# A change to a kernel

A Trainium2 kernel in Tile. Each change is traced through the code before it is run; then its result is given, and at the end why.

## The inputs

From the reference program:

~~~python
D_MODEL = 2048
BATCH = 1
SEQ = 256
DEPTH = 1
GRID_W = 64
MEM_LEN = 256
ATT_HEAD_DIM = 128
ATT_WIDTH = D_MODEL // 2
ATT_HEADS = ATT_WIDTH // ATT_HEAD_DIM
ATT_KV_HEADS = 2
Q_BLOCK = 128
ROPE_THETA = 10000.0
ML_WIDTH = D_MODEL - ATT_WIDTH
ML_HEADS = 4
ML_V_DIM = ML_WIDTH // ML_HEADS
ML_QK_DIM = ML_V_DIM // 2
ML_CHUNK = 64
MIX_WIDTH = ATT_WIDTH + ML_WIDTH
IN_SPLITS = (ATT_WIDTH, ATT_KV_HEADS * ATT_HEAD_DIM, ATT_KV_HEADS * ATT_HEAD_DIM,
             ML_HEADS * ML_QK_DIM, ML_HEADS * ML_QK_DIM, ML_WIDTH, ML_WIDTH,
             2 * ML_HEADS, 2 * ML_HEADS)
IN_TOTAL = sum(IN_SPLITS)
XA_HEADS = 4
XA_HEAD_DIM = D_MODEL // XA_HEADS
PEER_HEADS = 8
PEER_NKEYS = 128
PEER_EXPERTS = PEER_NKEYS * PEER_NKEYS
PEER_TOPK = 16
PEER_QDIM = 256
PEER_BLOCK = 128
ALPHA = (2.0 * DEPTH) ** 0.25
BETA = (8.0 * DEPTH) ** -0.25
LN_EPS = 1e-5
RMS_EPS = 1e-6
kernel_name = "hybrid_attn_mlstm_peer_encoder"
_first_inputs = setup_inputs
~~~

The reference program's inputs, by name, type and shape:

~~~text
x: float32 [1, 256, 2048]
mem: float32 [1, 256, 2048]
w_in: float32 [1, 2048, 4624]
b_igate: float32 [1, 2, 4]
b_fgate: float32 [1, 2, 4]
att_q_norm: float32 [1, 128]
att_k_norm: float32 [1, 128]
ml_norm: float32 [1, 1024]
w_out: float32 [1, 2048, 2048]
ln1_g: float32 [1, 2048]
ln1_b: float32 [1, 2048]
xa_wq: float32 [1, 2048, 2048]
xa_wk: float32 [1, 2048, 2048]
xa_wv: float32 [1, 2048, 2048]
xa_wo: float32 [1, 2048, 2048]
ln2_g: float32 [1, 2048]
ln2_b: float32 [1, 2048]
peer_wq: float32 [1, 2048, 2048]
peer_subkeys: float32 [1, 8, 2, 128, 128]
peer_u: float32 [1, 16384, 2048]
peer_v: float32 [1, 16384, 2048]
ln3_g: float32 [1, 2048]
ln3_b: float32 [1, 2048]
~~~

## The kernel

This version passes the check below. Parts that the changes do not touch are left out, as marked.

~~~python
# ... lines 1 to 4 stand in the diff
from concourse import mybir
from concourse.masks import make_identity
F32 = mybir.dt.float32
F32R = mybir.dt.float32r
U32 = mybir.dt.uint32
AF = mybir.ActivationFunctionType
ALU = mybir.AluOpType
AX = mybir.AxisListType
P = 128
T = 256
NT = 2
D = 2048
KT = D // P
ALPHA = 2.0 ** 0.25
LN_EPS = 1e-5
RMS_EPS = 1e-6
# ... lines 21 to 27 stand in the diff
         dbg=None, nq=NQ):
    nc = tc.nc
    V, S, G, PE = nc.vector, nc.scalar, nc.gpsimd, nc.tensor
    dbg = dbg or {}
    def dump(name, ap):
        if name in dbg:
            nc.sync.dma_start(dbg[name], ap)
    ctx = ExitStack()
    def pool(name, bufs=1, space=None, stack=ctx):
        kw = {"space": space} if space is not None else {}
        return stack.enter_context(tc.tile_pool(name=name, bufs=bufs, **kw))
# ... lines 39 to 48 left out
    dram = pool("dram", 1, bass.MemoryType.DRAM)
    def tp_tile(name):
        return ps_tp.tile([P, 512], F32, name=name, tag="tp")
    def ms_tile(name):
        return ps_ms.tile([P, 512], F32, name=name, tag="ms")
    def pj_tile(name):
        return ps_pj.tile([P, 512], F32, name=name, tag="pj")
    def raw_tile(name):
        return raw_p.tile([P, 2048], F32, name=name, tag="raw")
    ident = cp.tile([P, P], F32, name="ident")
    make_identity(nc, ident)
    iota = cp.tile([P, P], F32, name="iota")
    G.iota(iota, [[1, P]], channel_multiplier=0, allow_small_or_imprecise_dtypes=True)
    eps_c = cp.tile([P, 2], F32, name="eps_c")
    G.memset(eps_c[:, 0:1], RMS_EPS)
    G.memset(eps_c[:, 1:2], LN_EPS)
    def copy_on(eng, dst, src):
        if eng == 0:
            S.copy(dst, src)
        else:
            V.tensor_copy(dst, src)
    def split(hi, lo, src):
        S.copy(hi, src)
        V.tensor_tensor(lo, src, hi.bitcast(F32), ALU.subtract)
    def rsqrt(dst, src, scale, eps_ap, tmp_pool, n, nm):
        v = tmp_pool.tile([P, n], F32, name=f"rsv_{nm}", tag=f"rsv{n}")
        t = tmp_pool.tile([P, n], F32, name=f"rst_{nm}", tag=f"rst{n}")
        V.tensor_scalar(v, src, scale, eps_ap, ALU.mult, ALU.add)
        S.activation(t, v, AF.Ln)
        S.activation(dst, t, AF.Exp, scale=-0.5)
        V.tensor_tensor(t, dst, dst, ALU.mult)
        V.tensor_tensor(t, t, v, ALU.mult)
        V.tensor_scalar(t, t, -0.5, 1.5, ALU.mult, ALU.add)
        V.tensor_tensor(dst, dst, t, ALU.mult)
# ... lines 83 to 85 left out
    def op_chunk(op, src, kg, nm):
        xs = raw_tile(f"{nm}s{kg}")[:, :1024].rearrange("p (k t) -> p k t", k=4)
        nc.sync.dma_start(xs, src[kg])
        hv, lv = op[0][:, kg * 4:kg * 4 + 4, :], op[1][:, kg * 4:kg * 4 + 4, :]
        split(hv, lv, xs)
    def proj_gen(op, w, width, nm, consumer, ps_tile=None, before=None):
        ps = [(ps_tile or pj_tile)(f"{nm}_ps{t}") for t in range(NT)]
        for kg in range(4):
            if before is not None:
                before(kg)
            raw = raw_tile(f"{nm}_r{kg}").rearrange("p (k c) -> p k c", k=4)[:, :, :width]
            nc.sync.dma_start(raw, w[kg])
            for k2 in range(2):
                hi = hi_p.tile([P, 1024], F32R, name=f"{nm}_h{kg}{k2}", tag="hi")
                lo = lo_p.tile([P, 1024], F32R, name=f"{nm}_l{kg}{k2}", tag="lo")
                hv = hi.rearrange("p (k c) -> p k c", k=2)[:, :, :width]
                lv = lo.rearrange("p (k c) -> p k c", k=2)[:, :, :width]
                split(hv, lv, raw[:, 2 * k2:2 * k2 + 2, :])
                for kk in range(2):
                    k = kg * 4 + k2 * 2 + kk
                    st, sp = k == 0, k == KT - 1
                    for t in range(NT):
                        s = slice(t * P, (t + 1) * P)
                        PE.matmul(ps[t][:, :width], op[0][:, k, s], hv[:, kk, :], start=st, stop=False)
                        PE.matmul(ps[t][:, :width], op[1][:, k, s], hv[:, kk, :], start=False, stop=False)
# ... lines 111 to 122 stand in the diff
    opA_p = pool("opA", 1, None, st1)
    st2 = ExitStack()
    ap_ = pool("attn", 1, None, st2)
    ap2 = pool("attn2", 2, None, st2)
    xop = new_op(opA_p, "xT")
    csr = raw_tile("csr")
# ... lines 129 to 132 left out
    nc.scalar.dma_start(grow[:, 0, :], att_q_norm.to_broadcast([P, P]))
    nc.scalar.dma_start(grow[:, 1, :], att_k_norm.to_broadcast([P, P]))
    bgate = ap_.tile([P, 16], F32, name="bgate")
    nc.scalar.dma_start(bgate[:, 0:8], b_igate.rearrange("o a b -> o (a b)").to_broadcast([P, 8]))
    nc.scalar.dma_start(bgate[:, 8:16], b_fgate.rearrange("o a b -> o (a b)").to_broadcast([P, 8]))
    tabc = ap_.tile([P, 2, NT, P], F32, name="tabc")
    tabs = ap_.tile([P, 2, NT, P], F32, name="tabs")
    for w_ in range(2):
        V.tensor_tensor(tabc[:, w_], cs[:, 0], grow[:, w_].unsqueeze(1).to_broadcast([P, NT, P]), ALU.mult)
        for hf in range(2):
            dst = tabs[:, w_].rearrange("p n (g h f) -> p n g h f", g=2, h=2)
            sn = cs[:, 1].rearrange("p n (g h f) -> p n g h f", g=2, h=2)
            gr = grow[:, w_].rearrange("p (g h f) -> p g h f", g=2, h=2)
            for n in range(NT):
                V.tensor_tensor(dst[:, n, :, hf, :], sn[:, n, :, hf, :], gr[:, :, 1 - hf, :], ALU.mult)
# ... lines 148 to 152 left out
    so = ap_.tile([P, NT, 1024], F32, name="so")
    gt = ap_.tile([P, NT, 16], F32, name="gt")
    G.memset(mva[:, :, :, 256:257], 1.0)
    def to_hA(c0):
        def f(ps):
            for t in range(NT):
                copy_on(t, hA[:, t, c0:c0 + 512], ps[t])
        return f
    def softmax_rows(sp, p, nblk, scale, nm):
        mx = ap2x.tile([P, nblk], F32, name=f"mx{nm}", tag=f"mx{nblk}")
        ls = ap2x.tile([P, nblk], F32, name=f"ls{nm}", tag=f"ls{nblk}")
        V.tensor_reduce(mx, sp, AX.X, ALU.max)
        V.tensor_scalar(mx, mx, -scale, None, ALU.mult)
        for j in range(nblk):
            S.activation(p[:, j, :], sp[:, j, :], AF.Exp, bias=mx[:, j:j + 1], scale=scale,
                         accum_out=ls[:, j:j + 1])
        V.reciprocal(ls, ls)
        for j in range(nblk):
            V.tensor_scalar(p[:, j, :], p[:, j, :], ls[:, j:j + 1], None, ALU.mult)
    ap2x = ap2
    def rope():
        ss = ap_.tile([P, NT, 10], F32, name="ss")
        for tt in range(NT):
            for h in range(10):
# ... lines 177 to 182 stand in the diff
        for tt in range(NT):
            for h0, nh, w_ in ((8, 2, 1), (0, 4, 0), (4, 4, 0)):
                qv = hA[:, tt, h0 * P:(h0 + nh) * P].rearrange("p (h f) -> p h f", h=nh)
                V.tensor_tensor(qv, qv, rs[:, tt, h0:h0 + nh].unsqueeze(2).to_broadcast([P, nh, P]), ALU.mult)
                t1 = ap2.tile([P, 4, P], F32, name=f"rt1_{tt}{h0}", tag="rt1", bufs=1)[:, :nh]
                t2 = ap2.tile([P, 4, P], F32, name=f"rt2_{tt}{h0}", tag="rt2")[:, :nh]
                q6 = qv.rearrange("p h (g a f) -> p h g a f", g=2, a=2)
                t6 = t2.rearrange("p h (g a f) -> p h g a f", g=2, a=2)
                s6 = tabs[:, w_, tt].rearrange("p (g a f) -> p g a f", g=2, a=2)
                for g_ in range(2):
                    for hf in range(2):
                        G.tensor_tensor(t6[:, :, g_, hf, :], q6[:, :, g_, 1 - hf, :],
# ... lines 195 to 200 stand in the diff
            tp = tp_tile(nm)
            for j in range(2):
                for tt in range(NT):
                    PE.transpose(tp[:, j * T + tt * P:j * T + (tt + 1) * P],
# ... lines 205 to 215 stand in the diff
                for j in range(2):
                    PE.matmul(sp[:, j * T:(j + 1) * T], qT[:, j, tt * P:(tt + 1) * P], kT[:, kv, :],
                              start=True, stop=True)
# ... lines 219 to 224 stand in the diff
                for sc in range(2):
                    for tt in range(NT):
                        PE.transpose(tp[:, sc * T + tt * P:sc * T + (tt + 1) * P],
                                     pts[tt][:, j, sc * P:(sc + 1) * P], ident)
                pT = ap2.tile([P, 2, T], F32, name=f"gpT{hp}{j}", tag="pT")
                copy_on(j, pT.rearrange("p a b -> p (a b)"), tp)
# ... lines 231 to 236 stand in the diff
    def mgates():
        V.tensor_tensor(gt, gt, bgate.unsqueeze(1).to_broadcast([P, NT, 16]), ALU.add)
        az = ap_.tile([P, NT, 8], F32, name="az")
        zf = gt[:, :, 8:16]
        S.activation(az, zf, AF.Abs)
        S.activation(az, az, AF.Exp, scale=-1.0)
        S.activation(az, az, AF.Ln, bias=1.0)
        V.scalar_tensor_tensor(zf, zf, 0.0, az, ALU.min, ALU.subtract)
        rows = raw_tile("gate_rows")
        li, lf, b = (rows[:4, i * 512:(i + 1) * 512].rearrange("p (a b) -> p a b", a=2) for i in range(3))
        zz = rows[:4, 1536:1536 + T]
        for dst, c0 in ((li, 0), (lf, 8)):
            tp = tp_tile(f"gtp{c0}")
            for d in range(2):
                for tt in range(NT):
                    PE.transpose(tp[:4, d * T + tt * P:d * T + (tt + 1) * P],
                                 gt[:, tt, c0 + 4 * d:c0 + 4 * d + 4], ident)
            V.tensor_copy(dst.rearrange("p a b -> p (a b)"), tp[:4, :])
# ... lines 255 to 260 stand in the diff
            V.tensor_tensor_scan(dr(b, d), dr(lf, d), zz, 0.0, ALU.add, ALU.add)
        V.tensor_tensor(li, li, b, ALU.subtract)
        for d in range(2):
            V.tensor_tensor_scan(dr(nM, d), dr(li, d), dr(li, d), 0.0, ALU.max, ALU.max)
# ... lines 265 to 270 stand in the diff
            for d in range(2):
                for tt in range(NT):
                    o = ((q * 2 + d) * NT + tt) * 4
                    PE.transpose(tp[:, o:o + 4], src[:, d, tt * P:(tt + 1) * P], ident[:4, :4])
        V.tensor_copy(col.rearrange("p a b c d -> p (a b c d)"), tp[:, :32])
        sel = ap_.tile([4, 4, P], F32, name="sel")
        V.tensor_copy(sel, ident[:4, :4].unsqueeze(2).to_broadcast([4, 4, P]))
        msk = ap_.tile([P, 2, P], F32, name="msk")
        G.memset(msk, 0.0)
        G.affine_select(msk[:, 0, :], msk[:, 0, :], pattern=[[1, P]], compare_op=ALU.is_ge, fill=NEG,
                        base=0, channel_multiplier=-1)
        G.affine_select(msk[:, 1, :], msk[:, 1, :], pattern=[[-1, P]], compare_op=ALU.is_ge, fill=NEG,
                        base=0, channel_multiplier=1)
# ... lines 284 to 289 stand in the diff
        tp = tp_tile(f"mqkp{h}")
        for tt in range(NT):
            PE.transpose(tp[:, tt * P:(tt + 1) * P], hA[:, tt, 1536 + h * P:1536 + (h + 1) * P], ident)
            PE.transpose(tp[:, T + tt * P:T + (tt + 1) * P], mk[:, tt, h * P:(h + 1) * P], ident)
        S.copy(qkT.rearrange("p a b -> p (a b)"), tp)
        sT = ms_tile(f"msT{h}")
        for st in range(2):
            PE.matmul(sT[:, st * T:(st + 1) * T], qkT[:, 1, st * P:(st + 1) * P], qkT[:, 0, :],
# ... lines 298 to 303 stand in the diff
            PE.matmul(bc[:, :T], sel[:, h, :], nM[:, d, :], start=True, stop=True)
            dd = ap2.tile([P, 3, P], F32, name=f"mD{h}{d}", tag="mD")
            V.tensor_tensor(dd[:, 0:2, :], bc[:, :T].rearrange("p (a b) -> p a b", a=2),
                            msk[:, d, :].unsqueeze(1).to_broadcast([P, 2, P]), ALU.add)
            for st in range(2):
                S.activation(dd[:, st, :], dd[:, st, :], AF.Exp, bias=col[:, 0, d, st, h:h + 1])
            so_, to_ = (0, 1) if d == 0 else (1, 0)
            S.activation(dd[:, 2, :], bc[:, to_ * P:(to_ + 1) * P], AF.Exp, bias=col[:, 0, d, so_, h:h + 1])
            for st in range(2):
# ... lines 313 to 318 stand in the diff
                o = ms_tile(f"mo{h}{tt}{d}")
                off = (d == 0 and tt == 1) or (d == 1 and tt == 0)
                PE.matmul(o[:, :257], W[d][:, tt, :], mva[:, tt, h, :], start=True, stop=not off)
                if off:
                    PE.matmul(o[:, :257], W[d][:, 2, :], mva[:, 1 - tt, h, :], start=False, stop=True)
                r = ap2.tile([P, 1], F32, name=f"mr{h}{tt}{d}", tag=f"mr{d}")
                V.tensor_tensor(r, o[:, 256:257], col[:, 1, d, tt, h:h + 1], ALU.max)
                V.scalar_tensor_tensor(r, o[:, 256:257], -1.0, r, ALU.mult, ALU.max)
                V.reciprocal(r, r)
                hv = hm[:, tt, h * 256:(h + 1) * 256]
                if d == 0:
                    S.activation(hv, o[:, :256], AF.Copy, scale=r)
                else:
# ... lines 332 to 337 stand in the diff
        rsqrt(rs.rearrange("p a b -> p (a b)"), mss.rearrange("p a b -> p (a b)"),
              1.0 / 256, eps_c[:, 0:1], ap_, 8, "ml")
        for tt in range(NT):
            for h in range(4):
                c = slice(h * 256, (h + 1) * 256)
                V.scalar_tensor_tensor(hm[:, tt, c], hm[:, tt, c], rs[:, tt, h:h + 1], so[:, tt, c],
                                       ALU.mult, ALU.mult)
        for kp in range(4):
            tp = tp_tile(f"mltp{kp}")
            for j in range(2):
                for tt in range(NT):
                    k = kp * 2 + j
                    PE.transpose(tp[:, j * T + tt * P:j * T + (tt + 1) * P], hm[:, tt, k * P:(k + 1) * P], ident)
            sl = slice(8 + kp * 2, 10 + kp * 2)
            split(mixop[0][:, sl, :], mixop[1][:, sl, :], tp.rearrange("p (a b) -> p a b", a=2))
    mlrow = raw_tile("mlrow")
    def sig(dst, src):
# ... lines 355 to 361 stand in the diff
        for t in range(NT):
            copy_on(t, mk[:, t, :], ps[t])
    def c_mv(h0):
        def f(ps):
            for t in range(NT):
                copy_on(t, mva[:, t, h0:h0 + 2, 0:256], ps[t].rearrange("p (a b) -> p a b", a=2))
        return f
# ... lines 369 to 375 stand in the diff
    def c_mo(c0, w):
        def f(ps):
            for t in range(NT):
                sig(so[:, t, c0:c0 + w], ps[t][:, :w])
# ... lines 380 to 402 stand in the diff
    st2.close()
    st2 = ExitStack()
    cr_ = pool("cross", 1, None, st2)
    cr2 = pool("cross2", 2, None, st2)
    ap2x = cr2
    res = acc_p.tile([P, NT, D], F32, name="res1", tag="acc")
    for tt in range(NT):
        nc.sync.dma_start(res[:, tt, :], x[0, tt * P:(tt + 1) * P, :])
    def add_res(bn, blk):
        def f(ps):
            c = slice(blk * 512, (blk + 1) * 512)
            for t in range(NT):
                V.scalar_tensor_tensor(res[:, t, c], res[:, t, c], ALPHA, ps[t], ALU.mult, ALU.add)
                V.bn_stats(bn[:, t, blk, :], res[:, t, c])
        return f
    def ln_stats(bn, nm, pl):
# ... lines 419 to 424 left out
        V.scalar_tensor_tensor(nb, mv[:, :, 0], -1.0, rs, ALU.mult, ALU.mult)
        return rs, nb, mv
    def ln_to_op(op, bn, li_, nm, pl, pl2):
        rs, nb, mv = ln_stats(bn, nm, pl)
        for blk in range(4):
            c = slice(blk * 512, (blk + 1) * 512)
            S.activation(res[:, 0, c], res[:, 0, c], AF.Identity, bias=nb[:, 0:1], scale=rs[:, 0:1])
            V.tensor_scalar(res[:, 1, c], res[:, 1, c], rs[:, 1:2], nb[:, 1:2], ALU.mult, ALU.add)
            for kp in range(2):
                tp = tp_tile(f"{nm}tp{blk}{kp}")
                tm = pl2.tile([P, 2, T], F32, name=f"{nm}tm{blk}{kp}", tag="lntm")
                k0 = blk * 4 + kp * 2
                for j in range(2):
                    for tt in range(NT):
                        PE.transpose(tp[:, j * T + tt * P:j * T + (tt + 1) * P],
                                     res[:, tt, (k0 + j) * P:(k0 + j + 1) * P], ident)
                for j in range(2):
                    V.tensor_scalar(tm[:, j, :], tp[:, j * T:(j + 1) * T],
                                    lnc[:, 2 * li_, k0 + j:k0 + j + 1], lnc[:, 2 * li_ + 1, k0 + j:k0 + j + 1],
                                    ALU.mult, ALU.add)
                hv, lv = op[0][:, k0:k0 + 2, :], op[1][:, k0:k0 + 2, :]
                S.copy(hv, tm)
                V.tensor_tensor(lv, tm, hv.bitcast(F32), ALU.subtract)
    def ln_res(g_row, b_row, nm):
        gr = raw_tile(f"{nm}g")
        br = raw_tile(f"{nm}b")
        nc.sync.dma_start(gr, g_row.to_broadcast([P, D]))
        nc.sync.dma_start(br, b_row.to_broadcast([P, D]))
        for t in range(NT):
            G.tensor_tensor(res[:, t, :], res[:, t, :], gr, ALU.mult)
            G.tensor_tensor(res[:, t, :], res[:, t, :], br, ALU.add)
    bn1 = cr_.tile([P, NT, 4, 6], F32, name="bn1")
    for blk in range(4):
        proj(mixop, w_out[blk], 512, f"wo{blk}", add_res(bn1, blk))
# ... lines 459 to 461 left out
    for kg in range(4):
        op_chunk(mop, memT, kg, "m")
    ckT = cr_.tile([P, KT, T], F32, name="ckT")
    cv = cr_.tile([P, NT, D], F32, name="cv")
    def block_T(dst, ps, nm):
        kb = cr2.tile([P, NT, 512], F32, name=f"kb{nm}", tag="kb")
        for t in range(NT):
            copy_on(t, kb[:, t, :], ps[t])
        for kp in range(2):
            tp = tp_tile(f"{nm}btp{kp}")
            for j in range(2):
                for tt in range(NT):
                    PE.transpose(tp[:, j * T + tt * P:j * T + (tt + 1) * P],
                                 kb[:, tt, (kp * 2 + j) * P:(kp * 2 + j + 1) * P], ident)
            copy_on(kp, dst[:, kp * 2:kp * 2 + 2, :], tp.rearrange("p (a b) -> p a b", a=2))
    for blk in range(4):
        proj(mop, xa_wk[blk], 512, f"wk{blk}",
             lambda ps, blk=blk: block_T(ckT[:, blk * 4:blk * 4 + 4, :], ps, f"k{blk}"))
    def c_v(blk):
        def f(ps):
            for t in range(NT):
                copy_on(t, cv[:, t, blk * 512:(blk + 1) * 512], ps[t])
        return f
    for blk in range(4):
        proj(mop, xa_wv[blk], 512, f"wv{blk}", c_v(blk))
    ln_res(ln1_g, ln1_b, "l1r")
    oop = new_op(opA_p, "oT")
    def cross_head(h):
        def f(ps):
            qT = cr2.tile([P, 4, T], F32, name=f"cqT{h}", tag="cqT")
            block_T(qT, ps, f"q{h}")
            sp = ms_tile(f"csp{h}")
            for tt in range(NT):
                for k in range(4):
                    PE.matmul(sp[:, tt * T:(tt + 1) * T], qT[:, k, tt * P:(tt + 1) * P], ckT[:, h * 4 + k, :],
# ... lines 497 to 499 left out
            tp = tp_tile(f"cpt{h}")
            for sc in range(2):
                for tt in range(NT):
                    PE.transpose(tp[:, sc * T + tt * P:sc * T + (tt + 1) * P],
                                 p[:, tt, sc * P:(sc + 1) * P], ident)
            pT = cr2.tile([P, 2, T], F32, name=f"cpT{h}", tag="cpT")
            S.copy(pT.rearrange("p a b -> p (a b)"), tp)
            for kp in range(2):
                o = ms_tile(f"co{h}{kp}")
                for j in range(2):
                    c0 = h * 512 + (kp * 2 + j) * P
                    for sc in range(2):
                        PE.matmul(o[:, j * T:(j + 1) * T], cv[:, sc, c0:c0 + P], pT[:, sc, :],
# ... lines 513 to 516 left out
    for h in range(4):
        proj(x1op, xa_wq[h], 512, f"wq{h}", cross_head(h))
    bn2 = cr_.tile([P, NT, 4, 6], F32, name="bn2")
    for blk in range(4):
        proj(oop, xa_wo[blk], 512, f"wx{blk}", add_res(bn2, blk))
    x2op = new_op(opB_p, "x2T")
    ln_to_op(x2op, bn2, 1, "l2", cr_, cr2)
    dump("x2_h", x2op[0].bitcast(F32))
    dump("x2_l", x2op[1].bitcast(F32))
    st2.close()
    st1.close()
# ... lines 528 to 554 stand in the diff
                    for tt in range(NT):
                        PE.transpose(tp[:, j * T + tt * P:j * T + (tt + 1) * P],
                                     qb[:, tt, (kp * 2 + j) * P:(kp * 2 + j + 1) * P], ident)
                copy_on(0, qT[:, kp * 2:kp * 2 + 2, :], tp.rearrange("p (a b) -> p a b", a=2))
            for tt in range(NT):
                sp = ms_tile(f"pss{blk}{tt}")
                for j in range(4):
                    PE.matmul(sp[:, j * P:(j + 1) * P], qT[:, j, tt * P:(tt + 1) * P], skT[:, blk * 4 + j, :],
# ... lines 563 to 574 stand in the diff
        def done(h):
            g = ghp.tile([P, NT, 512], F32, name=f"gh{q}", tag="gh")
# ... lines 577 to 609 stand in the diff
                for j in range(2):
                    ev = eq[:, j * 16:(j + 1) * 16, :]
# ... lines 612 to 654 stand in the diff
    atp = pool("at", 2, None, stV)
    Gt = {}
# ... lines 657 to 663 stand in the diff
        ah = aop.tile([P, 4, T], F32R, name=f"ah{q}", tag="ah")
        al = aop.tile([P, 4, T], F32R, name=f"al{q}", tag="al")
        for b in range(2):
            tp = tp_tile(f"ta{q}_{b}")
            for a in range(2):
                for t in range(NT):
                    PE.transpose(tp[:, a * T + t * P:a * T + (t + 1) * P],
                                 ghs[q][:, t, (2 * b + a) * P:(2 * b + a + 1) * P], ident)
# ... lines 672 to 679 stand in the diff
            V.tensor_tensor(al[:, sl, :], at, ah[:, sl, :].bitcast(F32), ALU.subtract)
# ... lines 681 to 687 stand in the diff
            nc.sync.dma_start(v, peer_v[q, half, ip])
            for ii in range(2):
                a = ip * 2 + ii
                vh = hi_p.tile([P, 1024], F32R, name=f"vh{q}{half}{a}", tag="hi")
                vl = lo_p.tile([P, 1024], F32R, name=f"vl{q}{half}{a}", tag="lo")
                S.copy(vh, v[:, ii, :])
                V.tensor_tensor(vl, v[:, ii, :], vh.bitcast(F32), ALU.subtract)
                st, sp = a == 0, a == 3
                for t in range(NT):
                    s = slice(t * P, (t + 1) * P)
                    for c in range(2):
                        dd = slice(c * 512, (c + 1) * 512)
                        PE.matmul(o[t][c], ah[:, a, s], vh[:, dd], start=st, stop=False)
                        PE.matmul(o[t][c], al[:, a, s], vh[:, dd], start=False, stop=False)
                for t in range(NT):
                    s = slice(t * P, (t + 1) * P)
                    for c in range(2):
                        dd = slice(c * 512, (c + 1) * 512)
                        PE.matmul(o[t][c], ah[:, a, s], vl[:, dd], start=False, stop=sp)
        for t in range(NT):
            for c in range(2):
                dd = slice(half * 1024 + c * 512, half * 1024 + (c + 1) * 512)
                if q == 0:
# ... lines 711 to 716 stand in the diff
        Agen(q)
# ... lines 718 to 726 stand in the diff
    nc.sync.dma_start(gr, ln3_g.to_broadcast([P, D]))
    nc.sync.dma_start(br, ln3_b.to_broadcast([P, D]))
    for blk in range(4):
        c = slice(blk * 512, (blk + 1) * 512)
# ... lines 731 to 737 stand in the diff
    ctx.close()
_OUTS = [((1, 256, 2048), 'float32')]
def _rope_tables():
    import numpy as np
    t = np.arange(256)
    inv = (np.float32(10000.0) ** (-np.arange(32, dtype=np.float32) / np.float32(32))).astype(np.float32)
# ... lines 744 to 748 left out
def _layout(inputs):
    import numpy as np
# ... lines 751 to 755 left out
    r = {"x": a["x"], "xT": cols(a["x"]), "memT": cols(a["mem"]),
         "w_inA": blocks(a["w_in"][0][:, :4096], 512), "w_inB": blocks(a["w_in"][0][:, 4096:], 264)}
    for n in ("b_igate", "b_fgate", "att_q_norm", "att_k_norm", "ml_norm"):
# ... lines 759 to 767 left out
    r["peer_wq"] = blocks(a["peer_wq"][0], 512)
    r["subkeysT"] = a["peer_subkeys"][0].reshape(16, P, P).transpose(2, 0, 1)
    r["peer_uT"] = a["peer_u"][0].reshape(NQ, 512, 4, 4, P).transpose(0, 2, 4, 3, 1)
# ... lines 771 to 775 left out
def kernel(**inputs):
    import numpy as _np
    import concourse.bacc as _bacc
    import concourse.tile as _tile
    from concourse import mybir as _mybir
    from concourse.bass_utils import run_bass_kernel_spmd as _run
    nc = _bacc.Bacc("TRN2", target_bir_lowering=False, num_devices=1)
    arrays, args = {}, []
    for name, a in _layout(inputs).items():
        arrays[f"in_{name}_dram"] = a
        args.append(nc.dram_tensor(f"in_{name}_dram", a.shape, _mybir.dt.from_np(a.dtype), kind="ExternalInput").ap())
    for i, (shape, dtype) in enumerate(_OUTS):
        dt = _mybir.dt.from_np(_np.dtype(dtype))
        args.append(nc.dram_tensor(f"out_{i}_dram", shape, dt, kind="ExternalOutput").ap())
# ... lines 790 to 794 left out
~~~

## The check

Each version is built for the chip and then run in the instruction-level simulator with its race detector on. The run must end, and the outputs must be finite and agree with the reference within bounds. A version can fail by a data race, a semaphore race, a deadlock, NaN or inf, wrong values, a read of memory that it has not written, or a refusal by the build. The simulator fills memory that was never written with NaN and refuses most reads of bytes that still belong to an earlier tile. Tile gives a tile its slot at its first write; tiles of one tag take their slots in the order in which the code first writes them, while other ready work may be reordered; a deadlock over slots is found when the kernel is built.

## Change 1, to the kernel above

~~~diff
--- before.py
+++ after.py
@@ -1,4 +1,5 @@
 import math
+from collections import deque
 from contextlib import ExitStack
 import concourse.bass as bass
 import concourse.tile as tile
@@ -21,7 +22,7 @@
 NEG = -1.0e30
 HEADS = 8
 NQ = 32
-LEAD = 10
+LEAD = 12
 def body(tc, x, xT, memT, w_inA, w_inB, b_igate, b_fgate, att_q_norm, att_k_norm, ml_norm, w_out,
          ln1_g, ln1_b, xa_wq, xa_wk, xa_wv, xa_wo, ln2_g, ln2_b, lncol,
          peer_wq, subkeysT, peer_uT, peer_v, ln3_g, ln3_b, cos_t, sin_t, out,
@@ -111,12 +112,19 @@
                     for t in range(NT):
                         s = slice(t * P, (t + 1) * P)
                         PE.matmul(ps[t][:, :width], op[0][:, k, s], lv[:, kk, :], start=False, stop=sp)
-            if kg == 1:
-                yield
-        consumer(ps)
-    def proj(*a, **k):
+            if kg == 3:
+                consumer(ps)
+            yield
+    side = deque()
+    def step(n):
+        while n > 0 and side:
+            if next(side[0], "end") == "end":
+                side.popleft()
+            else:
+                n -= 1
+    def proj(*a, n=0, **k):
         for _ in proj_gen(*a, **k):
-            pass
+            step(n)
     lnc = cp.tile([P, 4, KT], F32, name="lnc")
     nc.scalar.dma_start(lnc, lncol)
     st1 = ExitStack()
@@ -177,6 +185,7 @@
                 scr = ap2.tile([P, 256], F32, name=f"sq{tt}{h}", tag="sq")
                 S.activation(scr[:, :P], hA[:, tt, h * P:(h + 1) * P], AF.Square,
                              accum_out=ss[:, tt, h:h + 1])
+            yield
         rs = ap_.tile([P, NT, 10], F32, name="rs")
         rsqrt(rs.rearrange("p a b -> p (a b)"), ss.rearrange("p a b -> p (a b)"),
               1.0 / P, eps_c[:, 0:1], ap_, 20, "qk")
@@ -195,6 +204,7 @@
                                         s6[:, g_, hf, :].unsqueeze(1).to_broadcast([P, nh, 32]), ALU.mult)
                 V.tensor_tensor(t1, qv, tabc[:, w_, tt].unsqueeze(1).to_broadcast([P, nh, P]), ALU.mult)
                 V.tensor_tensor(qv, t1, t2, ALU.add)
+                yield
     def gqa():
         kT = ap_.tile([P, 2, T], F32, name="kT")
         def heads_T(dst, h0, nm):
@@ -205,11 +215,13 @@
                                  hA[:, tt, (h0 + j) * P:(h0 + j + 1) * P], ident)
             V.tensor_copy(dst.rearrange("p a b -> p (a b)"), tp)
         heads_T(kT, 8, "kTtp")
+        yield
         scale = P ** -0.5
         for hp in range(4):
             kv = hp // 2
             qT = ap2.tile([P, 2, T], F32, name=f"qT{hp}", tag="qT")
             heads_T(qT, hp * 2, f"qTtp{hp}")
+            yield
             pts = []
             for tt in range(NT):
                 sp = ms_tile(f"gsp{hp}{tt}")
@@ -219,6 +231,7 @@
                 p = ap2.tile([P, 2, T], F32, name=f"gp{hp}{tt}", tag=f"gp{tt}", bufs=1)
                 softmax_rows(sp.rearrange("p (a b) -> p a b", a=2), p, 2, scale, f"g{hp}{tt}")
                 pts.append(p)
+                yield
             o = ms_tile(f"go{hp}")
             for j in range(2):
                 tp = tp_tile(f"gpt{hp}{j}")
@@ -231,6 +244,7 @@
                 for sc in range(2):
                     PE.matmul(o[:, j * T:(j + 1) * T], hA[:, sc, 1280 + kv * P:1280 + (kv + 1) * P],
                               pT[:, sc, :], start=sc == 0, stop=sc == 1)
+                yield
             split(mixop[0][:, hp * 2:hp * 2 + 2, :], mixop[1][:, hp * 2:hp * 2 + 2, :],
                      o.rearrange("p (a b) -> p a b", a=2))
     ml = {}
@@ -255,6 +269,7 @@
         nM = ap_.tile([4, 2, T], F32, name="nM")
         eg = lf
         G.memset(zz, 0.0)
+        yield
         def dr(a, d):
             return a[:, d, :] if d == 0 else a[:, d, ::-1]
         for d in range(2):
@@ -265,6 +280,7 @@
         V.tensor_tensor(eg, b, nM, ALU.add)
         S.activation(eg.rearrange("p a b -> p (a b)"), eg.rearrange("p a b -> p (a b)"), AF.Exp, scale=-1.0)
         V.tensor_scalar(nM, nM, -1.0, None, ALU.mult)
+        yield
         col = ap_.tile([P, 2, 2, NT, 4], F32, name="gcol")
         tp = tp_tile("gcoltp")
         for q, src in ((0, li), (1, eg)):
@@ -284,6 +300,7 @@
         ml.update(nM=nM, col=col, sel=sel, msk=msk)
         mss = ap_.tile([P, NT, 4], F32, name="mss")
         ml.update(hm=hm, mss=mss)
+        yield
     def mlstm(h):
         nM, col, sel, msk, hm, mss = (ml[k] for k in ("nM", "col", "sel", "msk", "hm", "mss"))
         qkT = ap2.tile([P, 2, T], F32, name=f"mqkT{h}", tag="mqkT")
@@ -298,6 +315,7 @@
                       start=True, stop=True)
         sS = ap2.tile([P, 2, T], F32, name=f"msS{h}", tag="msS", bufs=1)
         S.activation(sS.rearrange("p a b -> p (a b)"), sT, AF.Copy, scale=P ** -0.5)
+        yield
         W = []
         for d in range(2):
             bc = tp_tile(f"mbc{h}{d}")
@@ -313,6 +331,7 @@
                 V.tensor_tensor(dd[:, st, :], sS[:, st, st * P:(st + 1) * P], dd[:, st, :], ALU.mult)
             V.tensor_tensor(dd[:, 2, :], sS[:, so_, to_ * P:(to_ + 1) * P], dd[:, 2, :], ALU.mult)
             W.append(dd)
+            yield
         for tt in range(NT):
             ps = []
             for d in range(2):
@@ -332,6 +351,7 @@
                     V.scalar_tensor_tensor(hv, o[:, :256], r, hv, ALU.mult, ALU.add)
             scr = ap2.tile([P, 256], F32, name=f"msq{h}{tt}", tag="sq")
             S.activation(scr, hv, AF.Square, accum_out=mss[:, tt, h:h + 1])
+            yield
     def mlstm_out():
         hm, mss = ml["hm"], ml["mss"]
         rs = ap_.tile([P, NT, 4], F32, name="mrs")
@@ -355,7 +375,7 @@
         S.activation(dst, src, AF.Exp, scale=-1.0)
     def sig2(c):
         for tt in range(NT):
-            G.tensor_scalar(so[:, tt, c], so[:, tt, c], 1.0, None, ALU.add)
+            V.tensor_scalar(so[:, tt, c], so[:, tt, c], 1.0, None, ALU.add)
             V.reciprocal(so[:, tt, c], so[:, tt, c])
             G.tensor_tensor(so[:, tt, c], so[:, tt, c], mlrow[:, c], ALU.mult)
     def c_mk(ps):
@@ -369,7 +389,7 @@
     def c_g(ps):
         for t in range(NT):
             V.tensor_copy(gt[:, t, :], ps[t][:, 248:264])
-        mgates()
+        side.append(mgates())
         for t in range(NT):
             sig(so[:, t, 776:1024], ps[t][:, 0:248])
         sig2(slice(776, 1024))
@@ -380,23 +400,24 @@
             sig2(slice(c0, c0 + w))
         return f
     xchunk = lambda kg: op_chunk(xop, xT, kg, "x")
-    proj(xop, w_inA[2], 512, "p2", to_hA(1024), before=xchunk)
+    proj(xop, w_inB[1], 264, "pg", c_g, before=xchunk)
     nc.scalar.dma_start(mlrow[:, :1024], ml_norm.to_broadcast([P, 1024]))
-    proj(xop, w_inA[0], 512, "p0", to_hA(0))
-    proj(xop, w_inA[1], 512, "p1", to_hA(512))
-    rope()
-    proj(xop, w_inB[1], 264, "pg", c_g)
-    gqa()
-    proj(xop, w_inA[3], 512, "p3", to_hA(1536))
-    proj(xop, w_inA[4], 512, "p4", c_mk)
-    proj(xop, w_inA[5], 512, "p5", c_mv(0))
-    mlstm(0)
-    mlstm(1)
-    proj(xop, w_inA[6], 512, "p6", c_mv(2))
-    mlstm(2)
-    mlstm(3)
-    proj(xop, w_inA[7], 512, "p7", c_mo(0, 512))
-    proj(xop, w_inB[0], 264, "p8", c_mo(512, 264))
+    proj(xop, w_inA[2], 512, "p2", to_hA(1024), n=1)
+    proj(xop, w_inA[0], 512, "p0", to_hA(0), n=1)
+    proj(xop, w_inA[1], 512, "p1", to_hA(512), n=1)
+    side.append(rope())
+    side.append(gqa())
+    proj(xop, w_inA[3], 512, "p3", to_hA(1536), n=2)
+    proj(xop, w_inA[4], 512, "p4", c_mk, n=2)
+    proj(xop, w_inA[5], 512, "p5", c_mv(0), n=2)
+    side.append(mlstm(0))
+    side.append(mlstm(1))
+    proj(xop, w_inA[6], 512, "p6", c_mv(2), n=3)
+    side.append(mlstm(2))
+    side.append(mlstm(3))
+    proj(xop, w_inA[7], 512, "p7", c_mo(0, 512), n=4)
+    proj(xop, w_inB[0], 264, "p8", c_mo(512, 264), n=4)
+    step(1000)
     mlstm_out()
     dump("att_h", mixop[0].bitcast(F32))
     dump("att_l", mixop[1].bitcast(F32))
@@ -528,27 +549,35 @@
     stU = ExitStack()
     ghp = pool("gh", min(LEAD, nq), None, stU)
     sm_ = pool("small", 1, None, stU)
-    gd = dram.tile([P, 8, P, 32], F32, name="gate_dram")
+    gd = dram.tile([P, 16, P, 16], F32, name="gate_dram")
     stA = ExitStack()
     ta = pool("topA", 1, None, stA)
     ta2 = pool("topA2", 2, None, stA)
+    toh = pool("toh", 6, None, stA)
     skT = ta.tile([P, 16, P], F32, name="skT")
     nc.sync.dma_start(skT, subkeysT)
-    slT = sm_.tile([P, 3, T], F32, name="slT")
-    tvs = [sm_.tile([P, 16, 16], F32, name=f"tv{t}") for t in range(NT)]
-    tis = [sm_.tile([P, 16, 16], U32, name=f"ti{t}") for t in range(NT)]
+    slT = ta.tile([P, 3, T], F32, name="slT")
+    tvs = [ta.tile([P, 16, 16], F32, name=f"tv{t}") for t in range(NT)]
+    tis = [ta.tile([P, 16, 16], U32, name=f"ti{t}") for t in range(NT)]
     def top16(vals, idx, src, scratch):
         V.max(vals[:, 0:8], src)
         V.max_index(idx[:, 0:8], vals[:, 0:8], src)
         V.match_replace(scratch, vals[:, 0:8], src, -3.0e38)
         V.max(vals[:, 8:16], scratch)
         V.max_index(idx[:, 8:16], vals[:, 8:16], scratch)
+    def topk1(blk, tt, sS):
+        for j in range(4):
+            scr = ta2.tile([P, P], F32, name=f"scr{blk}{tt}{j}", tag="scr")
+            top16(tvs[tt][:, blk * 4 + j, :], tis[tt][:, blk * 4 + j, :], sS[:, j, :], scr)
+            if j % 2:
+                yield
     def c_pq(blk):
         def f(ps):
-            qb = ta.tile([P, NT, 512], F32, name=f"pqb{blk}", tag="pqb")
+            qbT = raw_tile(f"pqb{blk}")
+            qb = qbT[:, :1024].rearrange("p (n c) -> p n c", n=NT)
             for t in range(NT):
                 copy_on(t, qb[:, t, :], ps[t])
-            qT = ta.tile([P, 4, T], F32, name=f"pqT{blk}", tag="pqT")
+            qT = qbT[:, 1024:].rearrange("p (k t) -> p k t", k=4)
             for kp in range(2):
                 tp = tp_tile(f"pqtp{blk}{kp}")
                 for j in range(2):
@@ -563,12 +592,10 @@
                               start=True, stop=True)
                 sS = ta2.tile([P, 4, P], F32, name=f"psS{blk}{tt}", tag="psS")
                 S.copy(sS.rearrange("p a b -> p (a b)"), sp)
-                for j in range(4):
-                    scr = ta2.tile([P, P], F32, name=f"scr{blk}{tt}{j}", tag="scr")
-                    top16(tvs[tt][:, blk * 4 + j, :], tis[tt][:, blk * 4 + j, :], sS[:, j, :], scr)
+                side.append(topk1(blk, tt, sS))
         return f
     for blk in range(4):
-        proj(x2op, peer_wq[blk], 512, f"pq{blk}", c_pq(blk))
+        proj(x2op, peer_wq[blk], 512, f"pq{blk}", c_pq(blk), n=1)
     ln_res(ln2_g, ln2_b, "l2r")
     ghs = {}
     def Ugen(q):
@@ -577,33 +604,29 @@
             for t in range(NT):
                 S.activation(g[:, t, :], h[t], AF.Gelu)
             ghs[q] = g
-        return proj_gen(x2op, peer_uT[q], 512, f"u{q}", done, ps_tile=ms_tile)
-    for q in range(min(LEAD, nq)):
-        for _ in Ugen(q):
-            pass
-    iF = [sm_.tile([P, HEADS, 16], F32, name=f"iF{t}") for t in range(NT)]
-    jF = [sm_.tile([P, HEADS, 16], F32, name=f"jF{t}") for t in range(NT)]
-    bS = [sm_.tile([P, HEADS, 16], F32, name=f"bS{t}") for t in range(NT)]
-    for tt in range(NT):
+        return proj_gen(x2op, peer_uT[q], 512, f"u{q}", done, ps_tile=pj_tile if q < LEAD else ms_tile)
+    def topk2(tt):
+        iF, jF, bS = (ta2.tile([P, HEADS, 16], F32, name=f"{n}{tt}", tag=n) for n in ("iF", "jF", "bS"))
         tf = ta2.tile([P, 16, 16], F32, name=f"tf{tt}", tag="tf")
         V.tensor_copy(tf, tis[tt])
+        tvv = tvs[tt].rearrange("p (h c) a -> p h c a", c=2)
+        tff = tf.rearrange("p (h c) a -> p h c a", c=2)
         for hp in range(4):
             cand = ta2.tile([P, 2, 16, 16], F32, name=f"cand{tt}{hp}", tag="cand")
-            tvv = tvs[tt].rearrange("p (h c) a -> p h c a", c=2)
-            tff = tf.rearrange("p (h c) a -> p h c a", c=2)
             pos = ta2.tile([P, 2, 16], U32, name=f"pos{tt}{hp}", tag="pos")
             for j in range(2):
                 h = hp * 2 + j
                 V.tensor_tensor(cand[:, j], tvv[:, h, 0, :].unsqueeze(2).to_broadcast([P, 16, 16]),
                                 tvv[:, h, 1, :].unsqueeze(1).to_broadcast([P, 16, 16]), ALU.add)
                 scr = ta2.tile([P, 256], F32, name=f"scc{tt}{h}", tag="scc")
-                top16(bS[tt][:, h, :], pos[:, j, :], cand[:, j].rearrange("p a b -> p (a b)"), scr)
+                top16(bS[:, h, :], pos[:, j, :], cand[:, j].rearrange("p a b -> p (a b)"), scr)
+                yield
             ab = ta2.tile([P, 2, 2, 16], U32, name=f"ab{tt}{hp}", tag="ab")
             V.tensor_scalar(ab[:, 0], pos, 4, None, ALU.logical_shift_right)
             V.tensor_scalar(ab[:, 1], pos, 15, None, ALU.bitwise_and)
             abf = ta2.tile([P, 2, 2, 16], F32, name=f"abf{tt}{hp}", tag="abf")
             V.tensor_copy(abf, ab)
-            for c, dst in ((0, iF[tt]), (1, jF[tt])):
+            for c, dst in ((0, iF), (1, jF)):
                 eq = ta2.tile([P, 32, 16], F32, name=f"eq{tt}{hp}{c}", tag="eq")
                 V.tensor_tensor(eq, abf[:, c].rearrange("p h k -> p (h k)").unsqueeze(2).to_broadcast([P, 32, 16]),
                                 iota[:, :16].unsqueeze(1).to_broadcast([P, 32, 16]), ALU.is_equal)
@@ -612,43 +635,50 @@
                     G.tensor_tensor(ev, ev, tff[:, hp * 2 + j, c, :].unsqueeze(1).to_broadcast([P, 16, 16]),
                                     ALU.mult)
                 V.tensor_reduce(dst[:, hp * 2:hp * 2 + 2, :].rearrange("p h k -> p (h k)"), eq, AX.X, ALU.add)
+            yield
         mxs = ta2.tile([P, HEADS], F32, name=f"mxs{tt}", tag="mxs")
-        V.tensor_copy(mxs, bS[tt][:, :, 0])
-        V.tensor_tensor(bS[tt], bS[tt], mxs.unsqueeze(2).to_broadcast([P, HEADS, 16]), ALU.subtract)
-        S.activation(bS[tt], bS[tt], AF.Exp)
-        V.tensor_reduce(mxs, bS[tt], AX.X, ALU.add)
+        V.tensor_copy(mxs, bS[:, :, 0])
+        V.tensor_tensor(bS, bS, mxs.unsqueeze(2).to_broadcast([P, HEADS, 16]), ALU.subtract)
+        S.activation(bS, bS, AF.Exp)
+        V.tensor_reduce(mxs, bS, AX.X, ALU.add)
         V.reciprocal(mxs, mxs)
-        V.tensor_tensor(bS[tt], bS[tt], mxs.unsqueeze(2).to_broadcast([P, HEADS, 16]), ALU.mult)
+        V.tensor_tensor(bS, bS, mxs.unsqueeze(2).to_broadcast([P, HEADS, 16]), ALU.mult)
         tp = tp_tile(f"sltp{tt}")
-        for i, src in enumerate((iF[tt], jF[tt], bS[tt])):
+        for i, src in enumerate((iF, jF, bS)):
             PE.transpose(tp[:, i * P:(i + 1) * P], src.rearrange("p h k -> p (h k)"), ident)
         V.tensor_copy(slT[:, :, tt * P:(tt + 1) * P], tp[:, :3 * P].rearrange("p (a b) -> p a b", a=3))
+        V.tensor_scalar(niT[:, tt * P:(tt + 1) * P], slT[:, 0, tt * P:(tt + 1) * P], -1.0, None, ALU.mult)
+        yield
+    niT = ta.tile([P, T], F32, name="niT")
+    def gates(tt):
+        for tch in range(tt * 8, tt * 8 + 8):
+            stg = raw_tile(f"stg{tch}").rearrange("p (i t) -> p i t", i=P)
+            for t4 in range(4):
+                gp = ms_tile(f"gp{tch}_{t4}")
+                for t1 in range(4):
+                    t = tch * 16 + t4 * 4 + t1
+                    ohj = toh.tile([P, P], F32, name=f"ohj{t}", tag="ohj")
+                    ohi = toh.tile([P, P], F32, name=f"ohi{t}", tag="ohi")
+                    V.tensor_scalar(ohj, iota, slT[:, 1, t:t + 1], slT[:, 2, t:t + 1], ALU.is_equal, ALU.mult)
+                    if t1 % 2:
+                        S.activation(ohi, iota, AF.Abs, bias=niT[:, t:t + 1])
+                        S.activation(ohi, ohi, AF.Relu, bias=1.0, scale=-1.0)
+                    else:
+                        V.tensor_scalar(ohi, iota, slT[:, 0, t:t + 1], None, ALU.is_equal)
+                    PE.matmul(gp[:, t1 * P:(t1 + 1) * P], ohj, ohi, start=True, stop=True)
+                S.copy(stg[:, :, t4 * 4:(t4 + 1) * 4].rearrange("p i t -> p t i"),
+                       gp.rearrange("p (t i) -> p t i", t=4))
+                yield
+            nc.sync.dma_start(gd[:, tch], stg)
+    for tt in range(NT):
+        side.append(topk2(tt))
+        side.append(gates(tt))
+    for q in range(min(LEAD, nq)):
+        for _ in Ugen(q):
+            step(2)
+    step(1000)
     dump("slT", slT)
     stA.close()
-    stB = ExitStack()
-    tb = pool("topB", 2, None, stB)
-    toh = pool("toh", 6, None, stB)
-    niT = tb.tile([P, T], F32, name="niT", bufs=1)
-    V.tensor_scalar(niT, slT[:, 0, :], -1.0, None, ALU.mult)
-    for tch in range(8):
-        stg = tb.tile([P, P, 32], F32, name=f"stg{tch}", tag="stg")
-        for t4 in range(8):
-            gp = pj_tile(f"gp{tch}_{t4}")
-            for t1 in range(4):
-                t = tch * 32 + t4 * 4 + t1
-                ohj = toh.tile([P, P], F32, name=f"ohj{t}", tag="ohj")
-                ohi = toh.tile([P, P], F32, name=f"ohi{t}", tag="ohi")
-                V.tensor_scalar(ohj, iota, slT[:, 1, t:t + 1], slT[:, 2, t:t + 1], ALU.is_equal, ALU.mult)
-                if t1 % 2:
-                    S.activation(ohi, iota, AF.Abs, bias=niT[:, t:t + 1])
-                    S.activation(ohi, ohi, AF.Relu, bias=1.0, scale=-1.0)
-                else:
-                    V.tensor_scalar(ohi, iota, slT[:, 0, t:t + 1], None, ALU.is_equal)
-                PE.matmul(gp[:, t1 * P:(t1 + 1) * P], ohj, ohi, start=True, stop=True)
-            S.copy(stg[:, :, t4 * 4:(t4 + 1) * 4].rearrange("p i t -> p t i"),
-                   gp.rearrange("p (t i) -> p t i", t=4))
-        nc.sync.dma_start(gd[:, tch], stg)
-    stB.close()
     stV = ExitStack()
     gp_ = pool("gate", 2, None, stV)
     aop = pool("aop", 2, None, stV)
@@ -657,7 +687,7 @@
     am = {}
     def Agen(q):
         if q % 2 == 0:
-            gg = gp_.tile([P, 8, 8, 32], F32, name=f"G{q}", tag="G")
+            gg = gp_.tile([P, 16, 8, 16], F32, name=f"G{q}", tag="G")
             nc.sync.dma_start(gg, gd[:, :, q * 4:q * 4 + 8, :])
             Gt[0] = gg
         gg = Gt[0]
@@ -672,8 +702,8 @@
             at = atp.tile([P, 2, T], F32, name=f"at{q}_{b}", tag="at")
             i0 = (q % 2) * 4 + 2 * b
             for a in range(2):
-                V.tensor_tensor(at[:, a, :].rearrange("p (c t) -> p c t", c=8),
-                                tp[:, a * T:(a + 1) * T].rearrange("p (c t) -> p c t", c=8),
+                V.tensor_tensor(at[:, a, :].rearrange("p (c t) -> p c t", c=16),
+                                tp[:, a * T:(a + 1) * T].rearrange("p (c t) -> p c t", c=16),
                                 gg[:, :, i0 + a, :], ALU.mult)
             sl = slice(2 * b, 2 * b + 2)
             S.copy(ah[:, sl, :], at)
@@ -681,7 +711,8 @@
         am[q] = (ah, al)
         ghs.pop(q)
     def Vhalf(q, half):
-        o = [[pj_tile(f"o{t}{c}_{q}{half}") for c in range(2)] for t in range(NT)]
+        free = q >= nq - LEAD and half == 1
+        o = [[(ms_tile if free and t == 0 else pj_tile)(f"o{t}{c}_{q}{half}") for c in range(2)] for t in range(NT)]
         ah, al = am[q]
         for ip in range(2):
             v = raw_tile(f"v{q}_{half}_{ip}").rearrange("p (i d) -> p i d", i=2)
@@ -711,6 +742,8 @@
                     V.scalar_tensor_tensor(res[:, t, dd], res[:, t, dd], ALPHA, o[t][c], ALU.mult, ALU.add)
                 else:
                     V.tensor_tensor(res[:, t, dd], res[:, t, dd], o[t][c], ALU.add)
+                if q == nq - 1:
+                    V.bn_stats(bn3[:, t, half * 2 + c, :], res[:, t, dd])
     bn3 = sm_.tile([P, NT, 4, 6], F32, name="bn3")
     for q in range(nq):
         ug = Ugen(q + LEAD) if q + LEAD < nq else iter(())
@@ -718,9 +751,7 @@
         for half in range(2):
             Vhalf(q, half)
             next(ug, None)
-    for blk in range(4):
-        for t in range(NT):
-            V.bn_stats(bn3[:, t, blk, :], res[:, t, blk * 512:(blk + 1) * 512])
+            next(ug, None)
     rs, nb, mv = ln_stats(bn3, "l3", sm_)
     gr = raw_tile("l3g")
     br = raw_tile("l3b")
@@ -731,7 +762,7 @@
         for t in range(NT):
             S.activation(res[:, t, c], res[:, t, c], AF.Identity, bias=nb[:, t:t + 1], scale=rs[:, t:t + 1])
             V.tensor_tensor(res[:, t, c], res[:, t, c], gr[:, c], ALU.mult)
-            G.tensor_tensor(res[:, t, c], res[:, t, c], br[:, c], ALU.add)
+            (G if t else V).tensor_tensor(res[:, t, c], res[:, t, c], br[:, c], ALU.add)
             nc.sync.dma_start(out[0, t * P:(t + 1) * P, c], res[:, t, c])
     stV.close()
     stU.close()
~~~

### Trace

1. The hunks, in order.
- The imports gain `deque`. `LEAD` goes 10 -> 12, which alters the `gh` pool depth and the prefill trips.
- `proj_gen` yields after every kg and calls `consumer(ps)` at kg 3. `side`, `step` and `proj(n=)` are new.
- `rope`, `gqa`, `mgates` and `mlstm` gain yields. They touch tags `sq`, `qT`, `gp*`, `ms`, `tp`, `mD` and the raw tile `gate_rows`.
- `sig2` moves its add from G to V on `so`. `c_g` appends `mgates()` to `side`.
- The projection order changes. `pg` with `c_g` comes first, then the `mlrow` DMA, then p2, p0, p1, and the side work is interleaved.
- `gd` and `stg` change from 8 chunks of 32 tokens to 16 of 16. `stg`, `qb` and `qT` move to the raw tag. `slT`, `tvs` and `tis` move to `ta`, and `toh` moves to `stA`.
- `topk1`, `topk2` and `gates` become generators. Prefill U products use `pj`, gate matmuls use `ms`.
- `G` and `at` views use 16. `Vhalf` takes `ms` for t=0 late on. `bn_stats` for LN3 moves into `Vhalf`, a second `next(ug)` is added, and one final add goes to V.

2. `proj_gen` trips. kg 0, 1, 2 each yield with no consumer. At kg 3 the last matmuls have `sp` true at k = 15, then `consumer(ps)` runs, then it yields. `proj` exhausts the generator, so each consumer runs once. In the V loop each q makes 2 x 2 = 4 calls of `next(ug, None)`. The fourth call runs kg 3 and `done`, so `ghs[q+12]` exists by the end of trip q. The last trip with a `ug` is q = 19, giving q+12 = 31. Every chunk is produced.

3. `step` counting. An ended generator is popped without lowering n, and order is FIFO. `mgates` has three yields. It is appended in the kg 3 consumer of pg, where n = 0 gives no step. In p2 with n=1, its first three resumes reach the third yield, after `ml.update(hm=hm, mss=mss)`. The fourth resume pops it. `mlstm` therefore finds its keys in `ml`.

4. Do rope and gqa see complete hA columns? `side.append(rope())` follows p2, p0 and p1, so columns 0:1536 are written. p3 writes 1536:2048, which is disjoint. Rope yields 2 + 6 = 8 times and gqa 1 + 4*5 = 21 times, 29 in all. p3, p4 and p5 give 3*4*2 = 24 steps, so gqa spills into p6, but FIFO keeps it ahead of `mlstm(0)`. `mk` comes from p4 and `mva` heads 0, 1 from p5, both before that append. Heads 2, 3 are appended after p6. The closing line is `step(1000)` before `mlstm_out()`.

5. Now the moved `pg` and everything its consumer reads. `c_g` does `V.tensor_copy(gt[:, t, :], ps[t][:, 248:264])`; gt is an output, fine. It then does `sig(so[:, t, 776:1024], ps[t][:, 0:248])`, which writes `so` from PSUM, also fine. Then `sig2(slice(776, 1024))` runs. The V add and reciprocal work on `so`, just written. The last line is `G.tensor_tensor(so[:, tt, c], so[:, tt, c], mlrow[:, c], ALU.mult)` with c = 776:1024. Who writes `mlrow[:, 776:1024]` before this?

6. `mlrow = raw_tile("mlrow")` only names a tile; no bytes are moved. The lines from there through the definitions of `sig`, `sig2`, `c_mk`, `c_mv`, `c_g` and `c_mo` are all printed, and none writes mlrow. The single writer is `nc.scalar.dma_start(mlrow[:, :1024], ml_norm.to_broadcast([P, 1024]))`. In the new text it stands after `proj(xop, w_inB[1], 264, "pg", c_g, before=xchunk)`.

7. Could the consumer be deferred past that DMA? Only `mgates()` goes to `side`. The `sig2` call is direct inside `c_g`, and `proj` runs `consumer(ps)` at kg 3 before it returns. Both tt trips of `sig2` are therefore traced before the DMA is traced. Dependencies follow trace order, so the DMA is ordered after these reads as a write after read, and not before them. In the version before, the order was p2, DMA, p0, p1, rope, pg, so the row was written first. The old writer-first order is gone.

8. What does the read meet? A tile gets its slot at its first write, and here the first access is a read. The read concerns bytes that mlrow never wrote: NaN where memory is fresh, or another raw tile's bytes, since `csr`, the x chunks and the weight chunks share tag `raw`. Either is refused or poisons `so[:, :, 776:1024]`. It happens on every schedule. The later calls `c_mo(0, 512)` and `c_mo(512, 264)` read mlrow after the DMA and are sound.

9. Remaining places: psS. `c_pq(0)` writes two `psS` tiles in a pool of 2. The two `topk1` have two yields each, so four steps. They fall at pq0 kg 3 and pq1 kg 0, 1, 2. Both finish tracing before `c_pq(1)` at pq1 kg 3 writes the next pair, so two slots suffice.

10. Gates. tt = 0 covers tch 0..7, tt = 1 covers 8..15. The token t = tch*16 + t4*4 + t1 reaches 255. `stg` is 128*16 = 2048 fp32, exactly one raw tile. `gd[:, tch]` is [P, P, 16]. `gg` [P, 16, 8, 16] reads q*4 to q*4+8, with last even q = 30 reading 120:128. `niT` is bound before any generator body runs and is written inside `topk2(tt)`, which precedes `gates(tt)`. `gates` yields with a part-filled `stg` while U raw tiles are loaded. The raw depth is left out, so slot pressure there cannot be settled.

11. PSUM use. In prefill, U takes two `pj` tiles and gates take `ms`, with [P,512] fp32 one bank each. In `Vhalf` with q >= 20 and half 1, no `ug` remains, so the two `ms` tiles are not contended by U. `bn3` is filled at q = 31 for half*2+c = 0..3, both t, after the accumulating add, so statistics see final values. The V and G elementwise swaps are SBUF only and legal. Pool depths and full SBUF totals rest on unprinted lines.

12. Weighing. The only certain fault is the `mlrow` read in `c_g` during the first projection, ahead of the DMA that first writes it. It is met early, either when the tile without a slot is read at build or when the simulator reads the bytes. NaN in the output would be a consequence, and a scheduler stall or build refusal is a lesser possibility. The version is expected to fail by a read of memory that was never written.

Verdict before the run: it reads memory that it has not written, or goes out of bounds (chance of passing: 4 in 100).

### Result

The version read memory that it had not written, or went out of bounds.

~~~text
RuntimeError: Attempt to read data for sbuf tensor mlrow_135 (id: 23) accessed memory that's uninitialized
~~~

## Trying a fix

Steps 5 to 8 found it: mlrow_135 in the message is the tile named by raw_tile("mlrow"), and the uninitialized read is the G.tensor_tensor of sig2 inside c_g. The repair must trace the row's DMA before that read. Every other printed mlrow read already follows that DMA.

~~~diff
--- before.py
+++ after.py
@@ -401,6 +401,6 @@
         return f
     xchunk = lambda kg: op_chunk(xop, xT, kg, "x")
+    nc.scalar.dma_start(mlrow[:, :1024], ml_norm.to_broadcast([P, 1024]))
     proj(xop, w_inB[1], 264, "pg", c_g, before=xchunk)
-    nc.scalar.dma_start(mlrow[:, :1024], ml_norm.to_broadcast([P, 1024]))
     proj(xop, w_inA[2], 512, "p2", to_hA(1024), n=1)
     proj(xop, w_inA[0], 512, "p0", to_hA(0), n=1)
~~~

The DMA fills columns 0:1024 before c_g reads 776:1024, so the read waits for the write, and both c_mo calls read the same row. The new cost is one raw slot held while pg also loads its x and weight chunks; the depth is left out, but mlrow was held through later projections before, so it likely suffices. A second fault hidden in the interleaved side work or the gate staging remains the larger risk. Chance of passing: 88 in 100.

The patched version passed the check.

The run confirms the order fix: the read of 776:1024 now follows its writer, and the raw slots suffice in this build, which the forecast could call no more than likely, since the depth is left out; the patched version was not run on a chip. It cures the fault by swapping two printed lines and keeps `pg` first. It gives up only a later start of the row's load: `mlrow` takes its raw slot before `pg` loads its chunks.

## Why change 1 failed

The deciding rule comes from code order: Tile draws dependencies among accesses as they are traced, so a write traced later is ordered after an earlier read and cannot feed it. Before the change the row's DMA stood after `p2` and `pg` after `rope()`, so the writer came first. On a chip, columns 776:1024 of `so` would be multiplied by whatever the slot held instead of `ml_norm` (not run).

The trace in hindsight. The verdict before the run was right. Steps 5 to 7 decided it and hold: the direct `sig2` call in `c_g`, the single writer of `mlrow`, and its place after `proj`. Recounted: 3 yields in `mgates`, 8 + 21 = 29 for `rope` and `gqa` against 24 steps, and q = 19 giving chunk 31. Step 8 left open whether the bytes were fresh or another raw tile's; the message says uninitialized. Step 10 left the part-filled `stg` among U's raw tiles open because the depth is left out, and step 11 the same for pool depths and SBUF totals. The patched version keeps those lines and passed, which settles them for the build and the simulator. The second fault that the forecast of the try held possible did not show. One sentence of step 10 is too wide: the bodies of `topk1` and of the earlier side work run before `niT` is bound, but none of them uses it, and the first body of `topk2` runs after it.

To carry over. When a change moves code ahead of other code, list every operand that the moved code reads, in its consumers and helpers too, and confirm that the write each read needs is traced before that read.
